# Within-chunk HGRN score levels computed on 64-row diagonal halves: PE matmuls into `pp` and the masked DVE copies into `st_t`

A Trainium2 kernel in raw Bass, reviewed for correctness before it was run.

## The reference

~~~python
import jax, jax.numpy as jnp
from jax import lax
import numpy as np
D_MODEL = 1024
BATCH = 1
SEQ = 512
DEPTH = 1
HGRN_HEADS = 8
HGRN_DK = 128
HGRN_DV = 128
HGRN_WIDTH = HGRN_HEADS * HGRN_DK
HGRN_CHUNK = 64
CONV_CH = D_MODEL // 2
CONV_WIDTH = 31
N_EXPERTS = 16
N_GROUPS = 4
EXPERTS_PER_GROUP = N_EXPERTS // N_GROUPS
TOP_K = 2
EXPERT_FF = 512
IN_COLS = 4 * HGRN_WIDTH + 2 * CONV_CH + 2 * D_MODEL
EPS = 1e-6
kernel_name = "hgrn2_conformer_gated_moe_adaln"
def _rmsnorm(x, g):
    xf = x.astype(jnp.float32)
    y = xf * lax.rsqrt(jnp.mean(xf * xf, axis=-1, keepdims=True) + EPS)
    return (y * g.astype(jnp.float32)).astype(x.dtype)
def _layernorm(x, g, b):
    xf = x.astype(jnp.float32)
    mu = jnp.mean(xf, axis=-1, keepdims=True)
    var = jnp.mean(jnp.square(xf - mu), axis=-1, keepdims=True)
    y = (xf - mu) * lax.rsqrt(var + EPS)
    return (y * g.astype(jnp.float32) + b.astype(jnp.float32)).astype(x.dtype)
def _modulate(h, shift, scale):
    return h * (1.0 + scale[:, None, :]) + shift[:, None, :]
def _hgrn2_chunkwise(q, k, v, log_f):
    B, S, H, DK = q.shape
    DV = v.shape[-1]
    N, C = S // HGRN_CHUNK, HGRN_CHUNK
    def to_chunks(t):
        return t.astype(jnp.float32).reshape(B, N, C, H, t.shape[-1]).transpose(1, 0, 3, 2, 4)
    qc, kc, vc = to_chunks(q), to_chunks(k), to_chunks(v)
    bc = jnp.cumsum(to_chunks(log_f), axis=-2)
    causal = jnp.tril(jnp.ones((C, C), dtype=bool))[:, :, None]
    def step(state, inp):
        q_, k_, v_, b_ = inp
        diff = b_[:, :, :, None, :] - b_[:, :, None, :, :]
        decay = jnp.where(causal, jnp.exp(jnp.where(causal, diff, 0.0)), 0.0)
        scores = jnp.einsum('bhtk,bhsk,bhtsk->bhts', q_, k_, decay)
        o_intra = jnp.einsum('bhts,bhsv->bhtv', scores, v_)
        o_inter = jnp.einsum('bhtk,bhkv->bhtv', q_ * jnp.exp(b_), state)
        b_last = b_[:, :, -1, :]
        k_dec = k_ * jnp.exp(b_last[:, :, None, :] - b_)
        new_state = jnp.exp(b_last)[..., None] * state + jnp.einsum('bhsk,bhsv->bhkv', k_dec, v_)
        return new_state, o_intra + o_inter
    state0 = jnp.zeros((B, H, DK, DV), jnp.float32)
    _, out = lax.scan(step, state0, (qc, kc, vc, bc))
    return out.transpose(1, 0, 3, 2, 4).reshape(B, S, H, DV).astype(v.dtype)
def _token_mixer(h, w_in, lb, onorm_g, w_o_hgrn, conv_w, conv_b, ln_g, ln_b, w_o_conv, w_out):
    B, S, _ = h.shape
    proj = h @ w_in
    cuts = [HGRN_WIDTH, 2 * HGRN_WIDTH, 3 * HGRN_WIDTH, 4 * HGRN_WIDTH,
            4 * HGRN_WIDTH + CONV_CH, 4 * HGRN_WIDTH + 2 * CONV_CH,
            4 * HGRN_WIDTH + 2 * CONV_CH + D_MODEL]
    q, fz, i, og, ca, cb, gate_a, gate_b = jnp.split(proj, cuts, axis=-1)
    f = lb + (1.0 - lb) * jax.nn.sigmoid(fz.astype(jnp.float32))
    log_f = jnp.log(f)
    k = (1.0 - f).astype(h.dtype)
    hs = (B, S, HGRN_HEADS, HGRN_DK)
    o = _hgrn2_chunkwise((q * (HGRN_DK ** -0.5)).reshape(hs), k.reshape(hs),
                         jax.nn.silu(i).reshape(B, S, HGRN_HEADS, HGRN_DV), log_f.reshape(hs))
    o = _rmsnorm(o, onorm_g).reshape(B, S, HGRN_HEADS * HGRN_DV) * jax.nn.silu(og)
    y_a = o @ w_o_hgrn
    u = ca * jax.nn.sigmoid(cb)
    kern = conv_w.astype(u.dtype).reshape(CONV_WIDTH, 1, CONV_CH)
    u = lax.conv_general_dilated(u, kern, window_strides=(1,), padding=[(CONV_WIDTH - 1, 0)],
                                 dimension_numbers=('NWC', 'WIO', 'NWC'),
                                 feature_group_count=CONV_CH) + conv_b
    u = jax.nn.silu(_layernorm(u, ln_g, ln_b))
    y_b = u @ w_o_conv
    merged = jax.nn.sigmoid(gate_a) * y_a + jax.nn.sigmoid(gate_b) * y_b
    return merged @ w_out
def _moe(h, w_router, router_bias, w_gate, w_up, w_down):
    B, S, D = h.shape
    T = B * S
    hf = h.reshape(T, D)
    scores = jax.nn.sigmoid((hf @ w_router).astype(jnp.float32))
    sel = scores + router_bias.astype(jnp.float32)
    grp = sel.reshape(T, N_GROUPS, EXPERTS_PER_GROUP)
    group_score = lax.top_k(grp, 2)[0].sum(-1)
    g_idx = jnp.argmax(group_score, axis=-1)
    in_grp = jnp.take_along_axis(grp, g_idx[:, None, None], axis=1)[:, 0]
    _, loc = lax.top_k(in_grp, TOP_K)
    e_idx = g_idx[:, None] * EXPERTS_PER_GROUP + loc
    w = jnp.take_along_axis(scores, e_idx, axis=1)
    w = w / jnp.sum(w, axis=-1, keepdims=True)
    comb = jnp.einsum('tk,tke->te', w, jax.nn.one_hot(e_idx, N_EXPERTS, dtype=jnp.float32)).astype(h.dtype)
    y = jnp.zeros_like(hf)
    for e in range(N_EXPERTS):
        a = jax.nn.silu(hf @ w_gate[e]) * (hf @ w_up[e])
        y = y + comb[:, e:e + 1] * (a @ w_down[e])
    return y.reshape(B, S, D)
def setup_inputs(seed: int = 0) -> dict:
    key = jax.random.key(seed)
    ks = jax.random.split(key, 24)
    f32 = jnp.float32
    def nrm(k, shape, scale):
        return jax.random.normal(k, shape, f32) * scale
    H_DV = HGRN_HEADS * HGRN_DV
    return {
        "x": nrm(ks[0], (BATCH, SEQ, D_MODEL), 1.0),
        "c": nrm(ks[1], (BATCH, D_MODEL), 1.0),
        "w_ada": nrm(ks[2], (DEPTH, D_MODEL, 6 * D_MODEL), 0.5 * D_MODEL ** -0.5),
        "b_ada": nrm(ks[3], (DEPTH, 6 * D_MODEL), 0.02),
        "norm_mix_g": 1.0 + nrm(ks[4], (DEPTH, D_MODEL), 0.02),
        "w_in": nrm(ks[5], (DEPTH, D_MODEL, IN_COLS), D_MODEL ** -0.5),
        "hgrn_lb_logits": nrm(ks[6], (DEPTH, HGRN_WIDTH), 0.5),
        "hgrn_onorm_g": 1.0 + nrm(ks[7], (DEPTH, HGRN_HEADS, HGRN_DV), 0.02),
        "w_o_hgrn": nrm(ks[8], (DEPTH, H_DV, D_MODEL), H_DV ** -0.5),
        "conv_w": nrm(ks[9], (DEPTH, CONV_WIDTH, CONV_CH), CONV_WIDTH ** -0.5),
        "conv_b": nrm(ks[10], (DEPTH, CONV_CH), 0.02),
        "conv_ln_g": 1.0 + nrm(ks[11], (DEPTH, CONV_CH), 0.02),
        "conv_ln_b": nrm(ks[12], (DEPTH, CONV_CH), 0.02),
        "w_o_conv": nrm(ks[13], (DEPTH, CONV_CH, D_MODEL), CONV_CH ** -0.5),
        "w_out": nrm(ks[14], (DEPTH, D_MODEL, D_MODEL), D_MODEL ** -0.5),
        "norm_ffn_g": 1.0 + nrm(ks[15], (DEPTH, D_MODEL), 0.02),
        "w_router": nrm(ks[16], (D_MODEL, N_EXPERTS), D_MODEL ** -0.5),
        "router_bias": nrm(ks[17], (N_EXPERTS,), 0.01),
        "w_gate_e": nrm(ks[18], (DEPTH, N_EXPERTS, D_MODEL, EXPERT_FF), D_MODEL ** -0.5),
        "w_up_e": nrm(ks[19], (DEPTH, N_EXPERTS, D_MODEL, EXPERT_FF), D_MODEL ** -0.5),
        "w_down_e": nrm(ks[20], (DEPTH, N_EXPERTS, EXPERT_FF, D_MODEL), EXPERT_FF ** -0.5),
        "final_norm_g": 1.0 + nrm(ks[21], (D_MODEL,), 0.02),
    }
def reference(x, c, w_ada, b_ada, norm_mix_g, w_in, hgrn_lb_logits, hgrn_onorm_g, w_o_hgrn,
              conv_w, conv_b, conv_ln_g, conv_ln_b, w_o_conv, w_out, norm_ffn_g,
              w_router, router_bias, w_gate_e, w_up_e, w_down_e, final_norm_g):
    p = jax.nn.softmax(hgrn_lb_logits.astype(jnp.float32), axis=0)
    lower_bounds = jnp.cumsum(p, axis=0) - p[0:1]
    c_act = jax.nn.silu(c)
    for l in range(DEPTH):
        mod = c_act @ w_ada[l] + b_ada[l]
        sh1, sc1, g1, sh2, sc2, g2 = jnp.split(mod, 6, axis=-1)
        h = _modulate(_rmsnorm(x, norm_mix_g[l]), sh1, sc1)
        x = x + g1[:, None, :] * _token_mixer(h, w_in[l], lower_bounds[l], hgrn_onorm_g[l], w_o_hgrn[l],
                                              conv_w[l], conv_b[l], conv_ln_g[l], conv_ln_b[l],
                                              w_o_conv[l], w_out[l])
        h = _modulate(_rmsnorm(x, norm_ffn_g[l]), sh2, sc2)
        x = x + g2[:, None, :] * _moe(h, w_router, router_bias, w_gate_e[l], w_up_e[l], w_down_e[l])
    return _rmsnorm(x, final_norm_g)
_drawn_inputs = setup_inputs
def setup_inputs(seed=0):
    import zlib
    import numpy as np
    out = dict(_drawn_inputs(seed))
    spreads = {}
    factors = {'norm_mix_g': 4.899,
     'hgrn_onorm_g': 22.958,
     'conv_b': 34.136,
     'conv_ln_g': 51.424,
     'conv_ln_b': 64.0,
     'final_norm_g': 7.608,
     'norm_ffn_g': 8.0,
     'router_bias': 8.0}
    for name, (base, spread) in spreads.items():
        noise = np.random.default_rng([zlib.crc32(name.encode()), seed]).standard_normal(out[name].shape)
        drawn = base * np.exp(spread * noise) if base else spread * noise
        out[name] = __import__('jax').numpy.asarray(drawn.astype(out[name].dtype))
    for name, factor in factors.items():
        out[name] = (out[name] * factor).astype(out[name].dtype)
    return out
~~~

## The kernel before

This version passed the check below.

Parts that the change does not touch are left out, as marked.

~~~python
from contextlib import ExitStack
import concourse.bass as bass
from concourse import mybir
import numpy as np
F32 = mybir.dt.float32
F32R = mybir.dt.float32r
I32 = mybir.dt.int32
ACT = mybir.ActivationFunctionType
ALU = mybir.AluOpType
AX = mybir.AxisListType
P = 128
T = 512
D = 1024
KT = D // P
TT = T // P
QH = 4
DK = 128
QSCALE = DK ** -0.5
CC = 512
CT = CC // P
CW = 31
PADW = CW - 1
NE = 16
FF = 512
EPS = 1e-6
CHW = 256
NUNIT = QH * TT
NLEV = 7
NJ = 24
NPAIR = 2 * T
PADIDX = 1 << 14
C_C, C_BADA, C_GMIX, C_LB, C_ON = 0, 8, 24, 32, 40
C_CW, C_CB, C_LG, C_LB2, C_WR = 48, 48 + CT * CW, 52 + CT * CW, 56 + CT * CW, 60 + CT * CW
C_ALL = C_WR + KT * NE
K_ID, K_ONE, K_MD, K_MC, K_MV, K_TRI, K_IO = 0, 128, 256, 384, 512, 640, 768
K_W4, K_VAL = K_IO + P, K_IO + P + 4
K_ALL = K_VAL + 2 * TT
ADA_DVE = (4, 1, 2, 3, 7)
# ... lines 39 to 51 left out
def trunk_kernel(nc, xT, x, cols, consts, masks, w_ada, b_ada_row, w_in, w_o_hgrn, w_o_conv,
# ... lines 53 to 65 left out
    with ctx:
# ... lines 67 to 86 left out
        f_t = at("f_t", "F", [P, QH, T])
        k_t = at("k_t", "K", [P, QH, T])
        q_t = at("q_t", "Q", [P, QH, T])
        v_t = at("v_t", "V", [P, TT, QH * DK])
        og_t = at("og_t", "OG", [P, QH, T])
        dg_t = at("dg_t", "DG", [P, QH, T])
        osq = at("osq", "V", [P, QH, T])
        st_t = at("st_t", "ST", [P, NUNIT, P])
        o_t = at("o_t", "ST", [P, QH, T])
        kd_t = at("kd_t", "TOT", [P, 3 * QH, P])
# ... lines 97 to 124 left out
        con_t = at("con_t", "CONST", [P, K_ALL])
        mask_t = at("mask_t", "MASK", [P, NLEV * 64], I32)
        tmp = at("tmp", "TMP", [P, 2, T])
        rst = at("rst", "RST", [P, T])
# ... lines 129 to 165 left out
        proj = ctx.enter_context(nc.psum_tensor("proj", [P, 2, 512], F32))
        pp = ctx.enter_context(nc.psum_tensor("pp", [P, 1024], F32))
        ha = ctx.enter_context(nc.psum_tensor("ha", [P, 4, 512], F32))
# ... lines 169 to 174 left out
        sem = lambda name: ctx.enter_context(nc.semaphore(name))
# ... lines 176 to 203 left out
        s_lvl = sem("level_done")
        s_st = sem("scores_set")
        s_qu = sem("q_updated")
        s_ku = sem("k_updated")
# ... lines 208 to 294 left out
        def chunk_used(eng, n):
            eng.wait_ge(s_tile, last_step[n] + 1)
        def tblk(ap, m, half):
            return ap.rearrange("p (b two m) -> p b two m", two=2, m=m)[:, :, half, :]
        def flat(t):
            return t[:, :, :].rearrange("p h t -> p (h t)") if len(t.shape) == 3 else t[:, :]
        SLOT = {}
# ... lines 302 to 311 left out
        O_NORM, O_SPLIT = {}, {}
# ... lines 313 to 318 left out
        POOL_SPLITS = [steps[at_step[z]][2] + 1 for z in (("q", 4), ("q", 6), ("gb", 6))]
# ... lines 320 to 328 left out
        ADA_AT = [52, 54, 55] + [q for q in range(at_step[("ga", 0)], at_step[("ya", 7)] + 1) if q % 4 != 3]
# ... lines 330 to 349 left out
        def expert_load(eng, e, c, part=None):
            w, kk = (w_gate, 4) if c < 2 else (w_up, 4) if c < 4 else (w_down, 2)
            src = w[0].rearrange("e (k p) n -> p e k n", p=P)[:, bass.ds(e, 1), kk * (c % 2):kk * (c % 2) + kk, :]
            dst = e_raw[c][:, :].rearrange("p (o k n) -> p o k n", o=1, k=kk)
            if part:
                dst, src = dst[:, :, 0:1, 0:part], src[:, :, 0:1, 0:part]
            eng.dma_start(dst, src).then_inc(s_er[c], 16)
        NCH = len(chunks)
        @block.sync
        def _(sp):
# ... lines 360 to 365 left out
            for n in range(NCH):
                if n == 2:
                    sp.dma_start(mask_t[:, :], masks).then_inc(s_par2, 16)
                if n >= 2:
                    sp.wait_ge(s_lo, n - 1)
# ... lines 371 to 406 left out
            with sp.Fori(2, before_last + 2) as i:
                e = sp.value_load(jobs_i[0:1, bass.ds(i, 1)], min_val=0, max_val=NE - 1)
                ep = sp.value_load(jobs_i[0:1, bass.ds(i - 1, 1)], min_val=0, max_val=NE - 1)
                epp = sp.value_load(jobs_i[0:1, bass.ds(i - 2, 1)], min_val=0, max_val=NE - 1)
                for chunks_, now, before in (((0, 1, 2, 3), e, ep), ((4, 5), ep, epp)):
                    with sp.If(now == before):
                        for c in chunks_:
                            raw_free(i, c)
                            expert_load(sp, now, c, 16)
                    with sp.Else():
                        for c in chunks_:
                            raw_free(i, c)
                            expert_load(sp, now, c)
            for c in (4, 5):
                sp.wait_ge(s_ld2, 2 * before_last + (c - 3))
                expert_load(sp, NE - 1, c)
            sp.wait_ge(s_ys, 16 * before_last + 48)
            for tt in range(TT):
                sp.dma_start(fin[tt][:, :, :], y_dram.rearrange("(c a p) d -> a p c d", c=2, p=P)[tt]).then_inc(s_fl[tt], 16)
            for tt in range(TT):
                sp.wait_ge(s_fo, tt + 1)
                sp.dma_start(out[P * tt:P * (tt + 1), :], fin[tt][:, 0, :]).then_inc(s_out, 16)
            sp.wait_ge(s_out, 16 * TT)
        @block.tensor
        def _(pe):
            def mm3(outap, a_hi, a_lo, b_hi, b_lo, first, last):
                pe.matmul(outap, a_hi, b_hi, start=first, stop=False)
                pe.matmul(outap, a_hi, b_lo, start=False, stop=False)
                return pe.matmul(outap, a_lo, b_hi, start=False, stop=last)
            pe.wait_ge(s_par, 16 * 2)
            for k in range(KT):
                pe.wait_ge(s_xsq, k + 1)
                mm = pe.matmul(pp[:, 0:T], mean_d, xsq[:, k, :], start=(k == 0), stop=(k == KT - 1))
            mm.then_inc(s_p0, 1)
            pe.wait_ge(s_ca, 1)
            for pc in (0, 4, 5, 1, 6, 2, 3, 7):
                if pc not in ADA_DVE:
                    pe.wait_ge(s_ada[pc], 16)
                else:
                    pe.wait_ge(s_ac[pc], KT)
                for j in (2 * pc, 2 * pc + 1):
                    cs = slice(P * (j % 2), P * (j % 2) + P)
                    dst = ha[:, pc % 4, 2 * (pc // 4) + j % 2:2 * (pc // 4) + j % 2 + 1]
                    if pc not in ADA_DVE:
                        for k in range(KT):
                            mm = pe.matmul(dst, ada_w[pc][:, k, cs], cact[:, k:k + 1],
                                           start=(k == 0), stop=(k == KT - 1))
                    else:
                        mm = pe.matmul(dst, ada_c[:, pc, cs], ones[:, 0:1], start=True, stop=True)
                if pc in (4, 1, 2, 7):
                    mm.then_inc(s_p0, 1)
            def level(qd, l):
                if l == 0:
                    for h in range(QH):
                        evacuated(pe, at_step[("q", 4 * qd + h)])
                    pe.wait_ge(s_dg, 4 * qd + 4)
                    if qd == 0:
                        pe.wait_ge(s_sq0, 1)
                    for u in range(NUNIT):
                        mm = pe.matmul(pp[:, u:u + 1], dg_t[:, u // TT, P * (u % TT):P * (u % TT) + P],
                                       ones[:, 0:1], start=True, stop=True)
                    mm.then_inc(s_lvl, 1)
                    return
                m = 1 << (l - 1)
                pe.wait_ge(s_st, 8 * qd + l)
                if l > 1:
                    pe.wait_ge(s_qu, NLEV * qd + l - 1)
                    pe.wait_ge(s_ku, NLEV * qd + l - 1)
                else:
                    pe.wait_ge(s_k, 4 * qd + 4)
                keys = P - m if m >= 16 else P
                for u in range(NUNIT):
                    h, c = u // TT, u % TT
                    mm = pe.matmul(pp[0:keys, 64 * u:64 * u + 64], k_t[:, h, P * c:P * c + keys],
                                   tblk(q_t[:, h, P * c:P * c + P], m, 1), start=True, stop=True)
                mm.then_inc(s_lvl, 1)
            def quad_part(what, qd):
                if what == "x1":
                    pe.wait_ge(s_ku, NLEV * (qd + 1))
                    pe.wait_ge(s_md, 12)
                    if qd:
                        pe.wait_ge(s_rt, 1)
                    for c in range(3):
                        for h in range(QH):
                            mm = pe.transpose(ha[:, c, P * h:P * h + P], k_t[:, h, P * c:P * c + P], ident)
                    mm.then_inc(s_x1, 1)
                elif what == "x2":
                    pe.wait_ge(s_kd, qd + 1)
                    for i in range(4):
                        evacuated(pe, at_step[("iv", 4 * qd + i)])
                    for c in range(3):
                        for h in range(QH):
                            mm = pe.matmul(ha[:, c, P * h:P * h + P], kd_t[:, QH * c + h, :],
                                           v_t[:, c, DK * h:DK * h + DK], start=True, stop=True)
                    mm.then_inc(s_x2, 1)
                elif what == "x3":
                    pe.wait_ge(s_ss, 5 * (qd + 1))
                    pe.wait_ge(s_st, 8 * (qd + 1))
                    pe.wait_ge(s_qu, NLEV * (qd + 1))
                    for h in range(QH):
                        for c in range(TT):
                            o = ha[:, h, P * c:P * c + P]
                            mm = pe.matmul(o, v_t[:, c, DK * h:DK * h + DK], st_t[:, TT * h + c, :],
                                           start=True, stop=(c == 0))
                            if c:
                                mm = pe.matmul(o, ss_t[:, c - 1, DK * h:DK * h + DK],
                                               q_t[:, h, P * c:P * c + P], start=False, stop=True)
                    mm.then_inc(s_x3, 1)
                else:
                    pe.wait_ge(s_oc, 2 * (qd + 1))
                    for h in range(QH):
                        mm = pe.matmul(ha[:, h, :], mean_v, osq[:, h, :], start=True, stop=True)
                    mm.then_inc(s_x4, 1)
            def layernorm_part(n):
                if n == 0:
                    pe.wait_ge(s_cv, CW * CT)
                    pe.wait_ge(s_st, 16)
                else:
                    pe.wait_ge(s_la, 1)
                for ct in range(CT):
                    mm = pe.matmul(pp[:, 512 * n:512 * n + 512], mean_c, (usq if n else acc)[:, ct, :],
                                   start=(ct == 0), stop=(ct == CT - 1))
                mm.then_inc(s_l1, 1)
            def rows_part(n):
                pe.wait_ge(s_aa, 16 * 8)
                if n:
                    pe.wait_ge(s_rw, 1)
                else:
                    pe.wait_ge(s_rt, 2)
                for b in range(4):
                    mm = pe.matmul(ha[:, b, :], ones, ada_acc[:, 2 * n + b // 2, 512 * (b % 2):512 * (b % 2) + 512],
                                   start=True, stop=True)
                mm.then_inc(s_ar, 1)
            for s, (kind, tile, n, t) in enumerate(steps):
                if t == 0:
                    pe.wait_ge(s_lo, n + 1)
                if s >= 2:
                    evacuated(pe, s - 2)
                hi, lo = chunk_view(w_hi, n), chunk_view(w_lo, n)
                bank = proj[:, s % 2, :]
                if kind in ("iv", "wo"):
                    a_hi, a_lo = (h_hi, h_lo) if kind == "iv" else (m_hi, m_lo)
                    for j in range(2):
                        tk = slice(P * (2 * t + j), P * (2 * t + j) + P)
                        for k in range(KT):
                            if kind == "wo" and tile == 0 and j == 0:
# ... lines 553 to 592 left out
            def logits(tt):
                pe.wait_ge(s_h2c, tt + 1)
                for k in range(KT):
                    mm = pe.matmul(pp[0:NE, P * tt:P * tt + P], cols_t[:, C_WR + NE * k:C_WR + NE * k + NE],
                                   h2T[:, k, P * tt:P * tt + P], start=(k == 0), stop=(k == KT - 1))
                return mm
# ... lines 599 to 607 left out
            for tt in range(TT):
                mm = pe.transpose(pp[:, 512 + NE * tt:512 + NE * tt + NE], sc_T[:, P * tt:P * tt + P], ident[0:NE, 0:NE])
            mm.then_inc(s_sT, 1)
            pe.wait_ge(s_dv, 1)
            chosen = rt[:, 20, :]
            pe.matmul(pp[:, 576:640], tri, chosen, start=True, stop=False)
            for t2 in range(TT - 1):
                for tt in range(t2 + 1, TT):
                    pe.matmul(pp[:, 576 + NE * tt:576 + NE * tt + NE], ones, chosen[:, NE * t2:NE * t2 + NE],
                              start=False, stop=(t2 == TT - 2))
            pe.matmul(pp[:, 640:704], ones, chosen, start=True, stop=True).then_inc(s_rk, 1)
            for c in range(2 * TT):
                pe.wait_ge(s_oh1, c + 1)
                mm = pe.matmul(pp[:, 704:704 + NJ], slot1[:, c, :], job1[:, c, :], start=(c == 0), stop=(c == 2 * TT - 1))
            mm.then_inc(s_ix, 1)
            gate_ps, up_ps = proj[:, 0, :], proj[:, 1, :]
            def tokens(i, first=False):
# ... lines 625 to 629 left out
                for k in range(KT):
                    mm = pe.transpose(pp[:, P * k:P * k + P], xg[:, P * k:P * k + P], ident)
                mm.then_inc(s_xp, 1)
            def half(i, c, ps):
                pe.wait_ge(s_lg2, 4 * i + c + 1)
                hi, lo = expert_view(e_hi[c], c), expert_view(e_lo[c], c)
# ... lines 636 to 640 left out
            def gate(i, first=False):
                pe.wait_ge(s_hel, i + 1)
                if not first:
                    pe.wait_ge(s_sg, i)
                half(i, 0, gate_ps)
                half(i, 1, gate_ps)
            def up(i, first=False):
                if not first:
                    pe.wait_ge(s_a, i)
                half(i, 2, up_ps)
                half(i, 3, up_ps)
            def act_t(i, first=False):
                pe.wait_ge(s_a, i + 1)
# ... lines 654 to 658 left out
            def down(i):
                pe.wait_ge(s_ael, i + 1)
                pe.wait_ge(s_y, i + 1)
                for c in (4, 5):
# ... lines 663 to 670 left out
                    mm.then_inc(s_eu[c], 1)
            tokens(0, True)
            gate(0, True)
            up(0, True)
            tokens(1)
            gate(1)
            act_t(0, True)
            up(1)
            before_last = pe.value_load(jobs_i[0:1, NJ:NJ + 1], min_val=14, max_val=21)
# ... lines 680 to 694 left out
        def _(act):
# ... lines 696 to 701 left out
            act.wait_ge(s_p0, 1)
            act.activation(rst[:, :], pp[:, 0:T], ACT.Sqrt, bias=eps_c[:, 0:1]).then_inc(s_sq0, 1)
            def load_table(func, n):
                if n:
# ... lines 706 to 775 left out
            def ada_load(g):
# ... lines 777 to 781 left out
                for pc in range(2):
                    col = 2 * D + CHW * (2 * (g // 2) + pc)
                    kk = slice(4 * (g % 2), 4 * (g % 2) + 4)
                    act.dma_start(ada_p[pc][:, kk, :], wa[:, kk, col:col + CHW]).then_inc(s_ap[g % 2], 16)
            def item(what):
# ... lines 787 to 800 left out
                elif what == ("ln", 1):
                    act.wait_ge(s_l1, 2)
                    act.wait_ge(s_rdone, 2)
                    act.activation(rst[:, :], pp[:, 512:1024], ACT.Sqrt, bias=eps_c[:, 0:1]).then_inc(s_la, 1)
                    for ct in range(CT):
                        act.wait_ge(s_ld, 3 + ct)
# ... lines 807 to 844 left out
            act.wait_ge(s_tile, len(steps))
            esplit(0, 0, True)
            h2T_copy(0)
            h2T_copy(1)
            esplit(0, 1, True)
            h2T_copy(2)
            h2T_copy(3)
            esplit(0, 2, True)
            act.wait_ge(s_lg, 1)
            act.activation(sc_T[:, :], pp[0:NE, 0:T], ACT.Sigmoid).then_inc(s_sc, 1)
            load_table(ACT.Silu, 2)
            esplit(0, 3, True)
            def silu(i, first=False):
                act.wait_ge(s_eu[1], i + 1)
# ... lines 859 to 863 left out
            def tokens_hi(i, first=False):
                act.wait_ge(s_xp, i + 1)
                if not first:
                    act.wait_ge(s_eu[3], i)
                act.activation(he_hi[:, :], pp[:, :], ACT.Copy).then_inc(s_heh, 1)
            def act_hi(i, first=False):
                act.wait_ge(s_ad, i + 1)
# ... lines 871 to 873 left out
            def body(i, second=False):
# ... lines 875 to 882 left out
                act_hi(i - 1, second)
            tokens_hi(0, True)
            act.wait_ge(s_jb, 1)
            before_last = act.value_load(jobs_i[0:1, NJ:NJ + 1], min_val=14, max_val=21)
            body(1, True)
            with act.Fori(2, before_last + 2) as i:
                body(i)
# ... lines 890 to 903 left out
        def _(dve):
# ... lines 905 to 917 left out
            def ada_first(*pieces):
                for k in range(KT):
                    for pc in pieces:
                        if k == 0:
                            dve.wait_ge(s_ada[pc], 16)
                            ins = dve.tensor_scalar(ada_c[:, pc, :], ada_w[pc][:, k, :], cact[:, k:k + 1], None,
                                                    ALU.mult)
                        else:
                            dve.wait_ge(s_ac[pc], k)
                            ins = dve.scalar_tensor_tensor(ada_c[:, pc, :], ada_w[pc][:, k, :], cact[:, k:k + 1],
                                                           ada_c[:, pc, :], ALU.mult, ALU.add)
                        ins.then_inc(s_ac[pc], 1)
            def split_lo(n):
                dve.wait_ge(s_hi, n + 1)
# ... lines 932 to 965 left out
            def evacuate(s, kind, tile, n, t):
# ... lines 967 to 979 left out
                elif kind == "q":
                    tile_ready(dve, s)
                    dve.wait_ge(s_k, tile + 1)
                    if qd:
                        dve.wait_ge(s_x3, 1)
                    dve.scalar_tensor_tensor(dg_t[:, h, :], bank, QSCALE, k_t[:, h, :],
                                             ALU.mult, ALU.mult).then_inc(s_dg, 1)
                    dve.scalar_tensor_tensor(q_t[:, h, :], bank, QSCALE, f_t[:, h, :],
                                             ALU.mult, ALU.mult).then_inc(free, 1)
                elif kind == "iv":
                    dve.wait_ge(s_sig, tmp_no2[s] + 1)
                    if qd:
                        dve.wait_ge(s_or, 2 * QH)
                    c0 = CHW * ((tile // 2) % 2)
                    dve.tensor_tensor(v_t[:, 2 * t:2 * t + 2, c0:c0 + CHW],
                                      bank.rearrange("p (a n) -> p a n", a=2),
                                      tmp[:, tmp_no[s] % 2, :].rearrange("p (a n) -> p a n", a=2),
# ... lines 997 to 1006 left out
                    dve.tensor_tensor(m, bank, m, ALU.mult).then_inc(free, 1)
                elif kind == "ya":
                    g = at_step[("ga", tile)]
                    tile_ready(dve, s)
                    evacuated(dve, g)
                    sl = tmp[:, tmp_no[g] % 2, :]
                    dve.tensor_tensor(sl, bank, sl, ALU.mult).then_inc(free, 1)
                    evacuated(dve, s)
                    evacuated(dve, at_step[("yb", tile)])
                    dve.tensor_tensor(sl, sl, mb_t[tile // 4][:, tile % 4, :], ALU.add).then_inc(s_mp, 1)
                    if tile == 7:
                        merged_lo(7)
                elif kind == "wo":
                    tile_ready(dve, s)
                    if tile == 0:
                        dve.wait_ge(s_rw, 1)
                        dve.wait_ge(s_x, 16)
                    else:
                        dve.wait_ge(s_x2d, tile)
                    c0 = CHW * (tile // 2)
                    r2 = rst[:, :].rearrange("p (a n) -> p a n", a=2)
                    dve.tensor_tensor(r2, bank.rearrange("p (a n) -> p a n", a=2),
                                      rows[:, 0:1, c0:c0 + CHW].broadcast_to([P, 2, CHW]), ALU.mult).then_inc(free, 1)
                    evacuated(dve, s)
                    xs = x2_t[:, 2 * t:2 * t + 2, c0:c0 + CHW]
                    dve.tensor_tensor(xs, xs, r2, ALU.add).then_inc(s_x2d, 1)
                    if tile == 3:
                        dve.wait_ge(s_rw, 2)
                        dve.wait_ge(s_gf, 16)
                        dve.scalar_tensor_tensor(rows[:, 2, :], rows[:, 2, :], 1.0, gffn[:, :],
                                                 ALU.add, ALU.mult).then_inc(s_n2, 1)
                        dve.wait_ge(s_n2, 1)
                        dve.wait_ge(s_mp, KT)
                    for old in range(4) if tile == 3 else (tile,) if tile > 3 else ():
                        dve.wait_ge(s_x2d, old + 1)
                        c1 = CHW * (old // 2)
                        ts = slice(2 * (old % 2), 2 * (old % 2) + 2)
                        dve.tensor_tensor(h2_t[:, ts, c1:c1 + CHW], x2_t[:, ts, c1:c1 + CHW],
                                          rows[:, 2:3, c1:c1 + CHW].broadcast_to([P, 2, CHW]),
                                          ALU.mult).then_inc(s_xg, 1)
            conv_at = [0]
            def conv(upto):
                while conv_at[0] < min(upto, CW * CT):
                    i = conv_at[0]
                    w, ct = i // CT, i % CT
                    src = u_t[:, ct, w:w + T]
                    tap = cols_t[:, C_CW + CW * ct + w:C_CW + CW * ct + w + 1]
                    if w == 0:
                        evacuated(dve, at_step[("ca", ct)])
                        dve.tensor_scalar(acc[:, ct, :], src, tap, cols_t[:, C_CB + ct:C_CB + ct + 1],
                                          ALU.mult, ALU.add).then_inc(s_cv, 1)
                    else:
                        dve.wait_ge(s_cv, i - CT + 1)
                        dve.scalar_tensor_tensor(acc[:, ct, :], src, tap, acc[:, ct, :],
                                                 ALU.mult, ALU.add).then_inc(s_cv, 1)
                    conv_at[0] += 1
            def item(what):
                if what[0] == "lev" and what[2] == 0:
                    qd = what[1]
                    dve.wait_ge(s_lvl, 8 * qd + 1)
                    if qd:
                        dve.wait_ge(s_ol, 4)
                    dve.tensor_tensor(st_t[:, :, :], ident.rearrange("p (o n) -> p o n", o=1).broadcast_to([P, NUNIT, P]),
                                      pp[:, 0:NUNIT].rearrange("p (u o) -> p u o", o=1).broadcast_to([P, NUNIT, P]),
                                      ALU.mult).then_inc(s_st, 1)
                elif what[0] == "lev":
                    qd, l = what[1], what[2]
                    m = 1 << (l - 1)
                    dve.wait_ge(s_lvl, 8 * qd + l + 1)
                    dve.wait_ge(s_st, 8 * qd + l)
                    dst = st_t[:, :, :].rearrange("p u (b two m) -> p u b two m", two=2, m=m)[:, :, :, 1, :]
                    if l == 1 and qd == 0:
                        dve.wait_ge(s_par2, 16)
                    msk = mask_t[:, 64 * (l - 1):64 * l].rearrange("p (o b m) -> p o b m", o=1, m=m)
                    dve.copy_predicated(dst, msk.broadcast_to([P, NUNIT, 64 // m, m]),
                                        pp[:, :].rearrange("p (u b m) -> p u b m", u=NUNIT, m=m)).then_inc(s_st, 1)
                    if l == 1:
                        dve.wait_ge(s_fd, 4 * qd + 4)
                    else:
                        dve.wait_ge(s_tot, NLEV * qd + l - 1)
                        dve.wait_ge(s_qu, NLEV * qd + l - 1)
                    qv = tblk(q_t[:, :, :].rearrange("p h t -> p (h t)"), m, 1)
                    tv = flat(tot[l - 1]).rearrange("p (b two) -> p b two", two=2)[:, :, 0:1]
                    dve.tensor_tensor(qv, qv, tv.broadcast_to([P, 1024 // m, m]), ALU.mult).then_inc(s_qu, 1)
                elif what[0] == "x2":
                    qd = what[1]
                    dve.wait_ge(s_x2, qd + 1)
                    dve.tensor_copy(ss_t[:, 0, :], ha[:, 0, :]).then_inc(s_ss, 1)
                    for c in (1, 2):
                        dec = tot[NLEV][:, :].rearrange("p (h c) -> p h c", c=TT)[:, :, c:c + 1]
                        dve.wait_ge(s_ss, 5 * qd + 2 * c - 1)
                        dve.tensor_tensor(ss_t[:, c, :].rearrange("p (h n) -> p h n", h=QH),
                                          ss_t[:, c - 1, :].rearrange("p (h n) -> p h n", h=QH),
                                          dec.broadcast_to([P, QH, DK]), ALU.mult).then_inc(s_ss, 1)
                        dve.wait_ge(s_ss, 5 * qd + 2 * c)
                        dve.tensor_tensor(ss_t[:, c, :], ss_t[:, c, :], ha[:, c, :], ALU.add).then_inc(s_ss, 1)
                elif what == ("ln", 0):
                    dve.wait_ge(s_l1, 1)
                    dve.tensor_tensor(acc[:, :, :], acc[:, :, :],
                                      pp[:, 0:T].rearrange("p (o t) -> p o t", o=1).broadcast_to([P, CT, T]),
                                      ALU.subtract).then_inc(s_ld, 1)
                elif what == ("ln", 1):
                    dve.wait_ge(s_la, 2)
                    dve.reciprocal(rst[:, :], rst[:, :]).then_inc(s_ld, 1)
                    dve.wait_ge(s_ld, 2)
                    for ct in range(CT):
                        dve.tensor_tensor(acc[:, ct, :], acc[:, ct, :], rst[:, :], ALU.mult).then_inc(s_ld, 1)
                    for ct in range(CT):
                        dve.wait_ge(s_la, 3 + ct)
                        dve.tensor_scalar(acc[:, ct, :], acc[:, ct, :], cols_t[:, C_LG + ct:C_LG + ct + 1],
                                          cols_t[:, C_LB2 + ct:C_LB2 + ct + 1], ALU.mult, ALU.add).then_inc(s_ld, 1)
                    for ct in range(CT):
                        dve.wait_ge(s_ld, 7 + ct)
                        dve.tensor_tensor(acc[:, ct, :], acc[:, ct, :], usq[:, ct, :], ALU.mult).then_inc(s_cz, 1)
                    for ct in range(CT):
                        dve.wait_ge(s_ch, ct + 1)
                        dve.tensor_tensor(cs_lo[:, ct, :], acc[:, ct, :], cs_hi[:, ct, :].bitcast(F32),
                                          ALU.subtract).then_inc(s_cl, 1)
            def o_norm(qd, h):
                dve.wait_ge(s_rt, qd + 1)
                dve.reciprocal(osq[:, h, :], osq[:, h, :]).then_inc(s_or, 1)
                dve.wait_ge(s_or, 2 * QH * qd + 2 * h + 1)
                g = cols_t[:, C_ON + 4 * qd + h:C_ON + 4 * qd + h + 1]
                dve.scalar_tensor_tensor(o_t[:, h, :], o_t[:, h, :], g, osq[:, h, :],
                                         ALU.mult, ALU.mult).then_inc(s_or, 1)
            def o_lo(qd, h):
                dve.wait_ge(s_oh, QH * qd + h + 1)
                dve.tensor_tensor(on_lo[qd][:, h, :], o_t[:, h, :], on_hi[qd][:, h, :].bitcast(F32),
                                  ALU.subtract).then_inc(s_ol, 1)
            def ada_half(g):
                for k in range(4):
                    for pc in range(2):
                        col = CHW * (2 * (g // 2) + pc)
                        dst = ada_acc[:, col // D, col % D:col % D + CHW]
                        if k == 0:
                            dve.wait_ge(s_ap[g % 2], 32 * (g // 2 + 1))
                            if g == 0:
                                dve.wait_ge(s_ab, 16)
                        if g % 2 or k:
                            dve.wait_ge(s_aa, 8 * g + 2 * k - 1 + pc)
                        kk = 4 * (g % 2) + k
                        dve.scalar_tensor_tensor(dst, ada_p[pc][:, kk, :], cact[:, kk:kk + 1], dst,
                                                 ALU.mult, ALU.add).then_inc(s_aa, 1)
            def merged_lo(tile):
                dve.wait_ge(s_mh, tile + 1)
                sl = tmp[:, tmp_no[at_step[("ga", tile)]] % 2, :]
# ... lines 1153 to 1186 left out
            n_r = [0]
            def go(ins):
                n_r[0] += 1
                ins.then_inc(s_r, 1)
            def settle():
                dve.wait_ge(s_r, n_r[0])
# ... lines 1193 to 1206 left out
            dve.wait_ge(s_sT, 1)
            scores = pp[:, 512:512 + TT * NE]
            tt_(by_tt(r(1)), by_tt(scores), rb_t[:, :].rearrange("p (o e) -> p o e", o=1).broadcast_to([P, TT, NE]), ALU.add)
            go(dve.tensor_copy(r(0), scores))
            settle()
            v = four(r(1))
            pairs = r(1).rearrange("p (g two) -> p g two", two=2)
            mx, mn = r(2, 0, 32), r(2, 32, 64)
            tt_(col(mx), pairs[:, :, 0:1], pairs[:, :, 1:2], ALU.max)
            tt_(col(mn), pairs[:, :, 0:1], pairs[:, :, 1:2], ALU.min)
            settle()
            top_, low, mid, second = [r(3, 16 * a, 16 * a + 16) for a in range(4)]
            halves = lambda ap, i: ap.rearrange("p (g two) -> p g two", two=2)[:, :, i:i + 1]
            tt_(col(top_), halves(mx, 0), halves(mx, 1), ALU.max)
            tt_(col(low), halves(mx, 0), halves(mx, 1), ALU.min)
# ... lines 1222 to 1269 left out
            cnt, nb, incl, start = [r(17, 16 * a, 16 * a + 16) for a in range(4)]
            go(dve.tensor_reduce(cnt, pp[:, 640:704].rearrange("p (a e) -> p e a", a=TT), AX.X, ALU.add))
            go(dve.tensor_copy(rank, pp[:, 576:640]))
            settle()
            go(dve.tensor_scalar(nb, cnt, float(P), 1.0, ALU.is_gt, ALU.add))
# ... lines 1275 to 1311 left out
            dve.wait_ge(s_ix, 1)
            go(dve.tensor_scalar(r(27, 0, NJ), pp[:, 704:704 + NJ], 0.0, float(PADIDX + 1), ALU.is_equal, ALU.mult))
            settle()
            go(dve.scalar_tensor_tensor(idx_s[:, :], pp[:, 704:704 + NJ], -1.0, r(27, 0, NJ), ALU.add, ALU.add))
            settle()
            dve.tensor_single_scalar(idx_g[:, :], idx_s[:, :], T - 1, ALU.bitwise_and).then_inc(s_ig, 1)
            dve.memset(nst[:, 0:1], 0.0).then_inc(s_y, 1)
            elo(0, 3)
            def tokens_lo(i):
                dve.wait_ge(s_heh, i + 1)
                dve.tensor_tensor(he_lo[:, :], pp[:, :], he_hi[:, :].bitcast(F32), ALU.subtract).then_inc(s_hel, 1)
            def product(i, first=False):
                dve.wait_ge(s_sg, i + 1)
# ... lines 1325 to 1347 left out
            before_last = dve.value_load(jobs_i[0:1, NJ:NJ + 1], min_val=14, max_val=21)
            body(1, True)
            with dve.Fori(2, before_last + 2) as i:
                body(i)
# ... lines 1352 to 1377 left out
        def _(pool):
# ... lines 1379 to 1390 left out
            def totals(qd):
# ... lines 1392 to 1395 left out
                for l in range(1, NLEV + 1):
                    src = flat(tot[l - 1]).rearrange("p (b two) -> p b two", two=2)
                    if l > 1:
                        pool.wait_ge(s_tot, NLEV * qd + l - 1)
# ... lines 1400 to 1407 left out
            for s, (kind, tile, n, t) in enumerate(steps):
                if t == 0 and n + 1 in POOL_SPLITS:
                    split_lo(n + 1)
                if kind == "fz":
                    pool.wait_ge(s_fd, tile + 1)
                    if tile >= QH:
                        pool.wait_ge(s_x1, 1)
                    pool.tensor_scalar(k_t[:, tile % QH, :], f_t[:, tile % QH, :], -1.0, 1.0,
                                       ALU.mult, ALU.add).then_inc(s_k, 1)
                    if tile % QH == QH - 1:
                        totals(tile // QH)
                for what in SLOT.get(s, ()):
                    if what[0] == "lev" and what[2] > 0:
# ... lines 1421 to 1426 left out
                        else:
                            pool.wait_ge(s_k, 4 * qd + 4)
                        kv = tblk(k_t[:, :, :].rearrange("p h t -> p (h t)"), m, 0)
                        tv = flat(tot[l - 1]).rearrange("p (b two) -> p b two", two=2)[:, :, 1:2]
                        pool.tensor_tensor(kv, kv, tv.broadcast_to([P, 1024 // m, m]), ALU.mult).then_inc(s_ku, 1)
                for qd, h in O_NORM.get(s, ()):
# ... lines 1433 to 1468 left out
            before_last = pool.value_load(jobs_i[0:1, NJ:NJ + 1], min_val=14, max_val=21)
            gather(0, True)
            gather(1)
            gather(2)
# ... lines 1473 to 1482 left out
def kernel(**inputs):
# ... lines 1484 to 1495 left out
    consts = np.concatenate([np.eye(P, dtype=np.float32), one, one / D, one / CC, one / DK,
                             np.triu(one, 1), np.tile(np.arange(P, dtype=np.float32), (P, 1)),
                             np.tile(np.array([4, 3, 2, 1], np.float32), (P, 1)),
# ... lines 1499 to 1517 left out
    for name, v in feed.items():
        v = np.ascontiguousarray(v)
        arrays[f"in_{name}"] = v
        args.append(nc.dram_tensor(f"in_{name}", v.shape, mybir.dt.from_np(v.dtype), kind="ExternalInput").ap())
    args.append(nc.dram_tensor("h2_rows", (T, D), F32, kind="Internal").ap())
    args.append(nc.dram_tensor("y_rows", (NPAIR, D), F32, kind="Internal").ap())
    args.append(nc.dram_tensor("out_0", (T, D), F32, kind="ExternalOutput").ap())
# ... lines 1525 to 1528 left out
~~~

## The change

For block sizes `m` below 64, every valid query/key pair of a 128-token chunk lies inside one 64-token half. The change therefore computes two 64-key by 32-query products per unit instead of one 128 by 64 product. The halves are stacked on partitions 0–63 and 64–127, so a level fills only `pp[:, 0:512]` and the predicated copies into `st_t` touch half the columns. The level with `m == 64` crosses the halves and keeps its 64-query form.

~~~diff
--- before.py
+++ after.py
@@ -473,13 +473,21 @@
                     pe.wait_ge(s_qu, NLEV * qd + l - 1)
                     pe.wait_ge(s_ku, NLEV * qd + l - 1)
                 else:
                     pe.wait_ge(s_k, 4 * qd + 4)
-                keys = P - m if m >= 16 else P
-                for u in range(NUNIT):
-                    h, c = u // TT, u % TT
-                    mm = pe.matmul(pp[0:keys, 64 * u:64 * u + 64], k_t[:, h, P * c:P * c + keys],
-                                   tblk(q_t[:, h, P * c:P * c + P], m, 1), start=True, stop=True)
+                if m == P // 2:
+                    for u in range(NUNIT):
+                        h, c = u // TT, u % TT
+                        mm = pe.matmul(pp[0:m, 64 * u:64 * u + 64], k_t[:, h, P * c:P * c + m],
+                                       q_t[:, h, P * c + m:P * c + P], start=True, stop=True)
+                else:
+                    keys = 64 - m if m >= 16 else 64
+                    for u in range(NUNIT):
+                        h, c = u // TT, u % TT
+                        for j in range(2):
+                            t0 = P * c + 64 * j
+                            mm = pe.matmul(pp[64 * j:64 * j + keys, 32 * u:32 * u + 32], k_t[:, h, t0:t0 + keys],
+                                           tblk(q_t[:, h, t0:t0 + 64], m, 1), start=True, stop=True)
                 mm.then_inc(s_lvl, 1)
             def quad_part(what, qd):
                 if what == "x1":
                     pe.wait_ge(s_ku, NLEV * (qd + 1))
@@ -1073,14 +1081,23 @@
                     qd, l = what[1], what[2]
                     m = 1 << (l - 1)
                     dve.wait_ge(s_lvl, 8 * qd + l + 1)
                     dve.wait_ge(s_st, 8 * qd + l)
-                    dst = st_t[:, :, :].rearrange("p u (b two m) -> p u b two m", two=2, m=m)[:, :, :, 1, :]
                     if l == 1 and qd == 0:
                         dve.wait_ge(s_par2, 16)
-                    msk = mask_t[:, 64 * (l - 1):64 * l].rearrange("p (o b m) -> p o b m", o=1, m=m)
-                    dve.copy_predicated(dst, msk.broadcast_to([P, NUNIT, 64 // m, m]),
-                                        pp[:, :].rearrange("p (u b m) -> p u b m", u=NUNIT, m=m)).then_inc(s_st, 1)
+                    if m == P // 2:
+                        dve.copy_predicated(st_t[:, :, m:P],
+                                            mask_t[:, 64 * (l - 1):64 * l].rearrange("p (o n) -> p o n", o=1).broadcast_to([P, NUNIT, m]),
+                                            pp[:, :].rearrange("p (u n) -> p u n", u=NUNIT)).then_inc(s_st, 1)
+                    else:
+                        for j in range(2):
+                            half = slice(64 * j, 64 * j + 64)
+                            dst = st_t[half, :, half].rearrange("p u (b two m) -> p u b two m", two=2, m=m)[:, :, :, 1, :]
+                            c0 = 64 * (l - 1) + 32 * j
+                            msk = mask_t[half, c0:c0 + 32].rearrange("p (o b m) -> p o b m", o=1, m=m)
+                            ins = dve.copy_predicated(dst, msk.broadcast_to([64, NUNIT, 32 // m, m]),
+                                                      pp[half, 0:512].rearrange("p (u b m) -> p u b m", u=NUNIT, m=m))
+                        ins.then_inc(s_st, 1)
                     if l == 1:
                         dve.wait_ge(s_fd, 4 * qd + 4)
                     else:
                         dve.wait_ge(s_tot, NLEV * qd + l - 1)
~~~

## The check

The check is the build for the chip, then a run in the instruction-level simulator with its race detector on. The run must end, and the outputs must be finite and agree with the reference within bounds. The ways it can end:

A. it passes
B. a data race: two accesses to the same memory (SBUF, PSUM or DRAM) that nothing orders, a PSUM bank conflict among them
C. a semaphore race: a wait that different increments can meet, or an increment or clear that is not ordered with a wait and can change what the wait sees
D. deadlock or hang: instructions wait on each other for ever, whether the build finds the cycle, the simulator stops, or the run times out
E. NaN or inf turns up in an output or on the way
F. wrong values: finite, but they differ from the reference by more than the check allows
G. a read of memory that was never written or still holds another tile's data, or an access out of bounds
H. the build refuses the kernel: no space, an operand or instruction that the hardware rules do not allow, or a check of the builder such as low-precision accumulation
I. the chip stops the program with an error

## The review, before the run

**Indices.** For `m < 64` a pair of blocks spans `2m <= 64`, so it never crosses a half. `tblk(q_t[:, h, t0:t0 + 64], m, 1)` gives `32/m` blocks of `m`, which is 32 queries. Unit `u` writes columns `32u..32u+31`, and 16 units fill exactly 512 columns, one bank. The old query order put 32 queries of the first half before 32 of the second, so `c0 = 64 * (l - 1) + 32 * j` on rows `half` picks the right mask block. `dst`, `msk` and data are all `[64, 16, 32/m, m]`. Safe.

**Matmul placement.** The outputs start at partition 0 or 64 with 64, 48 or 32 rows, each fitting a 64-column tile. `k_t` and `q_t` appear to be plain fp32. The two halves share a bank but occupy different quadrants, and each is a single `start=True, stop=True` product. One half's clear therefore cannot touch the other's bits. Safe.

**Semaphores.** `s_lvl` still rises once per level, on the last matmul. `s_st` still rises once per level, on the `j == 1` copy, so the `8 * qd + l` waits keep their meaning. The `j == 0` copy has no increment and relies on in-order DVE completion, as the PE code does with its last `mm`. The two copies touch disjoint partitions. At levels 1 to 7, PE rewrites `pp` only after `pe.wait_ge(s_st, 8 * qd + l)`. `layernorm_part(0)` waits for `s_st` at 16. Probably safe.

**Stale rows, levels 5 and 6.** With `keys` at 48 or 32, the last `m` rows of each half are not rewritten, yet `pp[half, 0:512]` reads them. Levels 1 to 4 wrote all 64 rows of both halves over those columns, so the bytes are finite and the mask discards them. Safe.

**Level 7, the place that deserves least trust.** The matmul writes `pp[0:m, 64 * u:64 * u + 64]`, which is partitions 0–63 over all 1024 columns. The copy reads `pp[:, :].rearrange("p (u n) -> p u n", u=NUNIT)`, which is all 128 partitions over 1024 columns. What wrote partitions 64–127 of columns 512–1023?

- Before the change, levels 1 to 4 did, because `keys` was `P` and unit 15 reached column 1023.
- Now levels 1 to 6 stop at column 511.
- The opening mean writes `pp[:, 0:T]`, columns 0–511.
- Level 0 writes columns 0–15.
- `layernorm_part(1)` writes 512–1023 only after `layernorm_part(0)`, which needs `s_st >= 16`, when both quads are finished.
- The router and expert uses of `pp` come later still.
- `proj` takes 2 banks, `pp` 2 and `ha` 4. That fills the 8 banks, so no other PSUM tensor shares these bytes.

In the code shown, quad 0's level 7 therefore reads a 64 by 512 block of PSUM that nothing has written, and the simulator holds NaN there. Quad 1 would repeat the read.

The mask should be zero on those rows, because keys 64–127 lie in the odd block. A pure select would leave `st_t` correct and finite. The result thus depends on whether the simulator objects to the operand itself. The old rule `P - m if m >= 16 else P` kept every read byte initialised, and the new columns lose that property. Reading only `pp[0:m, ...]` into `st_t[0:m, :, m:P]` under `mask_t[0:m, ...]` would remove the question.

**Numerics.** The valid products contract over the same 128 features, so values should not move.

Chances: A 0.36, B 0.04, C 0.01, D 0.01, E 0.13, F 0.03, G 0.38, H 0.03, I 0.01.

Forecast: G

## The result

The version read memory that it had not written, or went out of bounds.

~~~text
RuntimeError: Attempt to read data for psum tensor pp (id: 2) accessed memory that's partially uninitialized
~~~

## The repair

A later version passed the same check. Against the failing version:

~~~diff
--- before.py
+++ after.py
@@ -1079,21 +1079,21 @@
                                       ALU.mult).then_inc(s_st, 1)
                 elif what[0] == "lev":
                     qd, l = what[1], what[2]
                     m = 1 << (l - 1)
                     dve.wait_ge(s_lvl, 8 * qd + l + 1)
                     dve.wait_ge(s_st, 8 * qd + l)
                     if l == 1 and qd == 0:
                         dve.wait_ge(s_par2, 16)
                     if m == P // 2:
-                        dve.copy_predicated(st_t[:, :, m:P],
-                                            mask_t[:, 64 * (l - 1):64 * l].rearrange("p (o n) -> p o n", o=1).broadcast_to([P, NUNIT, m]),
-                                            pp[:, :].rearrange("p (u n) -> p u n", u=NUNIT)).then_inc(s_st, 1)
+                        dve.copy_predicated(st_t[0:m, :, m:P],
+                                            mask_t[0:m, 64 * (l - 1):64 * l].rearrange("p (o n) -> p o n", o=1).broadcast_to([m, NUNIT, m]),
+                                            pp[0:m, :].rearrange("p (u n) -> p u n", u=NUNIT)).then_inc(s_st, 1)
                     else:
                         for j in range(2):
                             half = slice(64 * j, 64 * j + 64)
                             dst = st_t[half, :, half].rearrange("p u (b two m) -> p u b two m", two=2, m=m)[:, :, :, 1, :]
                             c0 = 64 * (l - 1) + 32 * j
                             msk = mask_t[half, c0:c0 + 32].rearrange("p (o b m) -> p o b m", o=1, m=m)
                             ins = dve.copy_predicated(dst, msk.broadcast_to([64, NUNIT, 32 // m, m]),
                                                       pp[half, 0:512].rearrange("p (u b m) -> p u b m", u=NUNIT, m=m))
                         ins.then_inc(s_st, 1)
~~~

## Why

The tool says that a read of `pp` touched memory that is "partially uninitialized". It names neither the instruction nor the region. The write counts and the repair together point to the level 7 predicated copy.

**What level 7 writes and reads.** Level 7 has `m = 64`. Its matmuls write `pp[0:m, 64 * u:64 * u + 64]` for 16 units, which is partitions 0–63 of columns 0–1023. Its copy reads `pp[:, :].rearrange("p (u n) -> p u n", u=NUNIT)`, which is all 128 partitions of those columns.

**Why that used to be covered.** Neither side of level 7 does anything new. The old rule `keys = P - m if m >= 16 else P` also gave 64 keys at `m = 64`, and the old copy also read all of `pp`. What changed is what the earlier levels leave behind.

In the old code, levels 1 to 4 (`m` of 1, 2, 4 and 8) used `keys = P` and wrote `pp[0:128, 64u:64u + 64]`. They covered every byte of the tensor. The upper partitions that level 7 read were stale but written.

In the new code, levels 1 to 6 write `pp[64 * j:64 * j + keys, 32 * u:32 * u + 32]`. Unit 15 ends at column 511. The other earlier writes shown stop there too: the opening mean fills `pp[:, 0:T]` and level 0 fills columns 0–15.

**Order of events in quad 0.**
- Levels 1 to 4 write all 128 partitions of columns 0–511.
- Level 7 adds partitions 0–63 of columns 512–1023.
- The copy waits for `s_lvl` at 8 and `s_st` at 7, then reads everything.

Partitions 64–127 of columns 512–1023, a 64 by 512 block, have no earlier writer in the lines shown. The next writer of that block in those lines, `layernorm_part(1)`, follows `layernorm_part(0)`. That part waits for `s_st` at 16, so it runs after both quads have made eight increments. The other half of the upper partitions, columns 0–511, was written, which fits the word "partially".

**The repair.** It limits all three operands of this one copy to `0:m`: `st_t[0:m, :, m:P]`, `mask_t[0:m, ...]` and `pp[0:m, :]`. The copy then reads exactly the partitions and columns that level 7's matmuls wrote.

This is a cure, not a silencing. Rows 64–127 hold keys from the upper half, which lie in the same block as the queries at this level, so level 7 has nothing to store there. `st_t` already holds level 0 and the `j == 1` copies on those rows. The repaired version passed with the store to them removed, so nothing needed it.

**Lines not involved.** The repair leaves the matmul split, the two-half copies for `m < 64`, the mask column offset `c0`, and every semaphore increment and wait as they were. The passing run therefore clears them, including the unrewritten rows at levels 5 and 6, which levels 1 to 4 had filled.

**What is not settled.** The mask's contents are in lines left out, so zeros on rows 64–127 are inferred from the block structure and from the two passing versions. Writing zeros into the unwritten block first, in place of narrowing the copy, is not run.

## On a chip

Probably only the checker objects: the mask should discard these rows, and the earlier version passed while the same copy read unrelated stale rows there. The Trainium skill's PSUM page says that PSUM data persists from earlier kernels, and reads 0.0 in the first kernel of a fresh NRT process, so the copy would meet old bytes or zeros. This rests on that page and the code; how the chip's predicated copy treats a NaN under a zero mask is not shown, and no chip run is shown.

## The review in hindsight

The review found the fault and chose the right letter. The deciding step was its question "What wrote partitions 64–127 of columns 512–1023?", followed by a list of every earlier writer with its last column. The list showed that the old `keys` rule had covered the block and the new levels stop at column 511. It also proposed the narrowing that the repair made.

Its one weakness was confidence. It left A at 0.36 beside G at 0.38 because "A pure select would leave `st_t` correct and finite". That asks whether the result is right, while the tool refused the read itself, a possibility that the review named and left open. The message shows a refused read, not a NaN in a value, so the 0.13 on E belonged with G as well.

## What to carry to other kernels

When a change shrinks what some steps write into a shared buffer, check every later reader of that buffer, including readers whose own code still does the same thing. A read that was legal only because earlier steps had filled the rest of the buffer stops being legal. A mask that discards the bytes does not excuse the read in this simulator, so check whether the source, mask and destination of a predicated copy can be limited to the rows that the producer wrote, and that the mask selects nothing in the rows dropped.
